# A change to a kernel

A Trainium2 kernel in raw Bass. Each change is traced through the code before it is run; then its result is given, and at the end why.

## The inputs

From the reference program:

~~~python
D_MODEL = 1024
BATCH = 1
SEQ = 256
DEPTH = 2
N_MIXERS = 2
DIFF_HEAD_DIM = 64
DIFF_HEADS = D_MODEL // (2 * DIFF_HEAD_DIM)
MOBA_HEAD_DIM = 64
MOBA_HEADS = D_MODEL // MOBA_HEAD_DIM
MOBA_BLOCK = 256
MOBA_TOPK = 3
Q_BLOCK = 128
MOBA_Q_CHUNK = 16
D_FF = 2816
N_EXPERTS = 8
TOP_K_EXPERTS = 2
D_EXPERT = 3584
NORM_EPS = 1e-6
SUBLN_EPS = 1e-5
N_DIFF_LAYERS = (DEPTH + 1) // 2
N_MOBA_LAYERS = DEPTH // 2
kernel_name = 'hybrid_diffattn_moba_moe_trunk'
_drawn_inputs = setup_inputs
def setup_inputs(seed: int = 0) -> dict:
    key = jax.random.key(seed)
    ks = jax.random.split(key, 18)
    D = D_MODEL
    nrm = jax.random.normal
    return {
        'x': nrm(ks[0], (BATCH, SEQ, D), jnp.float32),
        'norm_mix': 1.0 + 0.02 * nrm(ks[1], (DEPTH, D), jnp.float32),
        'norm_ffn': 1.0 + 0.02 * nrm(ks[2], (DEPTH, D), jnp.float32),
        'diff_w_qkv': nrm(ks[3], (N_DIFF_LAYERS, D, 3 * D), jnp.float32) * D ** -0.5,
        'diff_w_o': nrm(ks[4], (N_DIFF_LAYERS, D, D), jnp.float32) * D ** -0.5,
        'diff_lambda': 0.1 * nrm(ks[5], (N_DIFF_LAYERS, 4, DIFF_HEAD_DIM), jnp.float32),
        'diff_subln': 1.0 + 0.02 * nrm(ks[6], (N_DIFF_LAYERS, 2 * DIFF_HEAD_DIM), jnp.float32),
        'moba_w_qkv': nrm(ks[7], (N_MOBA_LAYERS, D, 3 * D), jnp.float32) * D ** -0.5,
        'moba_w_o': nrm(ks[8], (N_MOBA_LAYERS, D, D), jnp.float32) * D ** -0.5,
        'ffn_w_gate': nrm(ks[9], (N_DIFF_LAYERS, D, D_FF), jnp.float32) * D ** -0.5,
        'ffn_w_up': nrm(ks[10], (N_DIFF_LAYERS, D, D_FF), jnp.float32) * D ** -0.5,
        'ffn_w_down': nrm(ks[11], (N_DIFF_LAYERS, D_FF, D), jnp.float32) * D_FF ** -0.5,
        'moe_router': nrm(ks[12], (N_MOBA_LAYERS, D, N_EXPERTS), jnp.float32) * D ** -0.5,
        'moe_w_gate': nrm(ks[13], (N_MOBA_LAYERS, N_EXPERTS, D, D_EXPERT), jnp.float32) * D ** -0.5,
        'moe_w_up': nrm(ks[14], (N_MOBA_LAYERS, N_EXPERTS, D, D_EXPERT), jnp.float32) * D ** -0.5,
        'moe_w_down': nrm(ks[15], (N_MOBA_LAYERS, N_EXPERTS, D_EXPERT, D), jnp.float32) * D_EXPERT ** -0.5,
        'final_norm': 1.0 + 0.02 * nrm(ks[16], (D,), jnp.float32),
    }
def setup_inputs(seed=0):
    import zlib
    import numpy as np
    out = dict(_drawn_inputs(seed))
    spreads = {}
    factors = {}
    for name, (base, spread) in spreads.items():
        noise = np.random.default_rng([zlib.crc32(name.encode()), seed]).standard_normal(out[name].shape)
        drawn = base * np.exp(spread * noise) if base else spread * noise
        out[name] = __import__('jax').numpy.asarray(drawn.astype(out[name].dtype))
    for name, factor in factors.items():
        out[name] = (out[name] * factor).astype(out[name].dtype)
    return out
~~~

## The kernel

This version passes the check below. Parts that the changes do not touch are left out, as marked.

~~~python
import math
from contextlib import ExitStack
import numpy as np
import concourse.bass as bass
from concourse import mybir
F32 = mybir.dt.float32
F32R = mybir.dt.float32r
I32 = mybir.dt.int32
U32 = mybir.dt.uint32
ALU = mybir.AluOpType
ACT = mybir.ActivationFunctionType
AX = mybir.AxisListType
P = 128
GROUP = 512
RING = 7
# ... lines 16 to 18 left out
GS = 8
SLOT = GS * GROUP
BIG = 1e30
def trunk(nc, x, norm_mix, norm_ffn, diff_w_qkv, diff_w_o, diff_lambda, diff_subln, moba_w_qkv, moba_w_o,
          ffn_w_gate, ffn_w_up, ffn_w_down, moe_router, moe_w_gate, moe_w_up, moe_w_down, final_norm, out):
    _, T, D = x.shape
    TB = T // P
    KD = D // P
    FF = ffn_w_gate.shape[2]
    E, DE = moe_w_gate.shape[1], moe_w_gate.shape[3]
    W = 512
    NF = -(-FF // W)
    NE = DE // W
    FBW = W // P
    PAIRS = D // P
    UNITS = PAIRS * TB
    EPS, SUB_EPS, SUB = 1e-6, 1e-5, 1.0 - (0.8 - 0.6 * math.exp(0.0))
# ... lines 36 to 43 left out
    def rows(w, r, n):
        return w[0][r:r + n, :].rearrange("(g p) n -> p g n", p=P)
    QKV = [("qk", 0), ("v", 0), ("qk", 1), ("qk", 2), ("v", 1), ("qk", 3)]
# ... lines 47 to 51 left out
        for kind, j in QKV:
# ... lines 53 to 98 left out
    item_slot = {key: j for j, key in enumerate(item_slots)}
    PAIRED = [(0, 1)] + [(c, 2) for c in range(1, NE, 2)]
    IS = len(item_slots)
    AHEAD_SLOTS = 2
    SHIFT = IS - AHEAD_SLOTS
    assert NE % 2
    IG = GS * IS
    KINDS = "sbsbsbs"
    LAST = len(KINDS)
    FEW = P // 2
    BIG_AT = [i for i in range(LAST) if KINDS[i] == "b"]
# ... lines 110 to 115 stand in the diff
    UP_END = {item_slot["up", c, wide, wide - 1]: (c, wide) for c, wide in PAIRED}
    TURN_AFTER = {item_slot["gate", 1, 2, 0]: [0], item_slot["down", 0, 1, 0]: [1, 2]}
    TURN_AFTER.update({item_slot["down", c - 2, 1, 0]: [c] for c in range(3, NE)})
    SCATTER_AT = {item_slot["gate", 3, 2, 0]: (0, 2), item_slot["gate", 5, 2, 0]: (2, 4)}
    assert LAST == E - 1 and FEW_AT[0] == 0 and len(FEW_AT) == 5
    assert IS % RING == 0 and IG % HL == 0 and all(g == GS for _, g in slots[-RING:])
    assert NG % 4 == 0 and all(g % 4 == 0 for _, g in slots)
    with ExitStack() as ctx:
        def sb(name, shape, dt=F32, stack=ctx):
            return stack.enter_context(nc.sbuf_tensor(name, shape, dt))
        def sem(name):
            return ctx.enter_context(nc.semaphore(name))
# ... lines 128 to 134 left out
        ahead = [sb("ahead0", [P, SLOT], F32, early)]
# ... lines 136 to 150 left out
        rowbuf = sb("rowbuf", [P, TB, D])
        rt = sb("rt", [P, KD, E])
        ident = sb("ident", [P, P])
        ones = sb("ones", [P, P])
        before = sb("before", [P, P])
# ... lines 156 to 159 left out
        ssq = sb("ssq", [P, 2, TB])
        rstd = sb("rstd", [P, 2, TB])
# ... lines 162 to 179 left out
        val = sb("val", [P, TB, D], F32, attn)
        probs = sb("probs", [P, 2, 2, T], F32, attn)
        lam = probs[:, 0, 0, :].rearrange("p (a d) -> p a d", a=4)
        lam_prod = probs[:, 0, 1, 0:64]
        junk = sb("junk", [P, P], F32, attn)
        probsT = sb("probsT", [P, 2, 4, P], F32, attn)
        dist = sb("dist", [P, 3 * P], F32, attn)
# ... lines 187 to 195 stand in the diff
        ihi = sb("ihi", [P, KD, P], F32R)
        ilo = sb("ilo", [P, KD, P], F32R)
        few_in = resT[:, KD - 2:KD, :].rearrange("p c (k t) -> p (c k) t", t=FEW)
        diagonals = sb("diagonals", [P, 2, 2, TB, P])
        spare = diagonals[:, :, :, :, :].rearrange("p w a b n -> p (w a b n)")
        few_rows_of = spare[:, 0:W]
        spread = spare[:, W:W + T]
        squares_of = sb("squares_of", [P, D])
        few_hid = squares_of[:, :].rearrange("p (c k t) -> p c k t", k=FBW, t=P)
# ... lines 205 to 250 left out
        psA = ctx.enter_context(nc.psum_tensor("psA", [P, 2, W], F32))
        psB = ctx.enter_context(nc.psum_tensor("psB", [P, 2, W], F32))
        psY = ctx.enter_context(nc.psum_tensor("psY", [P, 4, W], F32))
        x_in = [sem(f"x_in{tb}") for tb in range(TB)]
        head_in = [sem(f"head_in{j}") for j in range(3)]
        gains_in = sem("gains_in")
        lam_in = sem("lam_in")
# ... lines 258 to 263 stand in the diff
        group_used = sem("group_used")
        ident_set = sem("ident_set")
        consts = sem("consts")
        scales_set = sem("scales_set")
# ... lines 268 to 271 left out
        ssq_done = sem("ssq_done")
        rstd_done = sem("rstd_done")
# ... lines 274 to 326 left out
        ihi_done = sem("ihi_done")
# ... lines 328 to 335 left out
        few_rows_set = sem("few_rows_set")
# ... lines 337 to 343 left out
        y_out = sem("y_out")
        scatter_mm = sem("scatter_mm")
        add_done = sem("add_done")
        m_silu = sem("m_silu")
        m_hid = sem("m_hid")
# ... lines 349 to 354 stand in the diff
        stored = sem("stored")
        block = ctx.enter_context(nc.Block())
        def repeat(ap, dim, n):
            layout = [list(d) for d in ap.ap]
# ... lines 359 to 361 left out
        def hid_of(c):
            return blocks(hidT, 2 * half_of(c), 2)
# ... lines 364 to 404 left out
        def out_row(tb):
            return blocks(resT, tb * KD // TB, KD // TB)
# ... lines 407 to 411 left out
        def ring_at(i, j):
            if not isinstance(i, int) or i:
                return (NS + SHIFT + j) % RING
            return (NS + (j if j < RING else j - AHEAD_SLOTS)) % RING
        def slot_landed(i, j):
            r = ring_at(i, j)
            last = max(s for s in range(NS) if s % RING == r)
            if isinstance(i, int) and i == 0:
                return full_at[last] + 16 * ((j if j < RING else j - AHEAD_SLOTS) // RING + 1)
            in_first = sum(1 for n in range(SHIFT) if (NS + n) % RING == r)
            return (i - 1) * (16 * IS // RING) + full_at[last] + 16 * (in_first + j // RING + 1)
        def used_at(i, m):
            return i * IG + (NG + m)
# ... lines 425 to 430 left out
        def hi_free(i, m):
            if m < HL:
                return used_at(0, GS * (RING + 1)) if i == BIG_AT[0] else used_at(i - 2, IG + m + 2 - HL)
            return used_at(i, m + 2 - HL)
        def hlo_at(i, c):
            return (i - few_before(i)) * NE + (c + 1)
        def ilo_at(i, k):
            return (i - few_before(i)) * KD + (k + 1)
        def few_at(i):
            return few_before(i) if isinstance(i, int) else i - len(BIG_AT)
        def y_parts(i):
# ... lines 442 to 447 stand in the diff
            return ap.rearrange("q (p g) -> q g p", p=P)
        def in_blocks(ap):
            return ap.rearrange("q (g p) -> q g p", p=P)
        def rows_of(i):
            return FEW if few(i) else P
# ... lines 453 to 457 left out
        PARTS = [(half, tb) for tb in range(TB) for half in range(2)]
# ... lines 459 to 470 left out
        def slot_bank(q):
            return psY[:, 2 + q, :]
# ... lines 473 to 475 left out
        def _(sp):
            for tb in range(TB):
                sp.dma_start(rowbuf[:, tb, :], x[0, tb * P:(tb + 1) * P, :]).then_inc(x_in[tb], 16)
            for s, (src, groups) in enumerate(slots):
                if s == 2:
                    sp.dma_start(lam, diff_lambda[0].partition_broadcast(P)).then_inc(lam_in, 16)
                    sp.dma_start(rt[:, :, :], moe_router[0].rearrange("(k p) e -> p k e", p=P)).then_inc(router_in, 16)
                if s >= RING:
                    sp.wait_ge(group_used, first_group[s - RING + 1])
                dst = ring[s % RING][:, 0:groups * GROUP]
                if s in paired:
                    dst = dst.rearrange("p (k a n) -> p k a n", a=2, n=T)
                    first = 0
                    if s == 0:
                        for j in range(3):
                            ks = slice(2 * j, 2 * j + 2)
                            for a in range(2):
                                sp.dma_start(dst[:, ks, a, :], src[:, ks, a, :]).then_inc(head_in[j], 16)
                        first = 6
                    for a in range(2):
                        sp.dma_start(dst[:, first:, a, :], src[:, first:, a, :]).then_inc(slot_full[s % RING], 16)
                else:
                    dst = dst.rearrange("p (k n) -> p k n", n=src.shape[2])
                    sp.dma_start(dst, src).then_inc(slot_full[s % RING], 16)
            used_past = sp.alloc_register("used_past")
            sp.reg_mov(used_past, NG + GS * (1 - RING))
            def load(i, j, dst, src):
                if is_ahead(i, j):
                    sp.dma_start(dst, src).then_inc(ahead_full[j - RING], 16)
                    return
# ... lines 506 to 511 stand in the diff
                    if first and j == RING:
                        sp.wait_ge(group_used, NG)
                    if first and j == RING + 1:
                        sp.wait_ge(logit_mm, 1)
                    if first and j == 2 * RING + AHEAD_SLOTS:
                        sp.reg_add(used_past, used_past, GS * AHEAD_SLOTS)
                    if kind == "down":
                        src = moe_w_down[0][e, c * W:(c + 1) * W, :]
                        if few(i) and c == 0:
                            src = src.rearrange("(h p g) n -> p h (g n)", p=P, g=2)
                        else:
                            src = src.rearrange("(p g) n -> p (g n)", p=P)
                    else:
                        w, rows = moe_w_gate if kind == "gate" else moe_w_up, D // wide
                        src = w[0][e, part * rows:(part + 1) * rows, c * W:(c + wide) * W].rearrange("(k p) n -> p k n", p=P)
# ... lines 527 to 533 stand in the diff
                e = sp.value_load(extra[0:1, 1 + i:2 + i], min_val=0, max_val=E - 1)
                item(i, e)
            n = n_items(sp)
# ... lines 537 to 547 stand in the diff
            def split_to(n):
                n = min(-(-n // lo_piece(n)) * lo_piece(n), NG)
                while split[0] < n:
                    m, size = split[0], hi_piece(split[0])
                    s, g = group_of[m]
                    if s == 0 and g < 6:
                        act.wait_ge(head_in[g // 2], 32)
                    elif s == 0 or g == 0:
                        act.wait_ge(slot_full[s % RING], full_at[s])
                    if m >= HL:
                        act.wait_ge(group_used, m + size - HL)
                    nc.scalar.copy(hi_of(m, size), part_of(ring, s, g, size)).then_inc(hi_done, size)
                    split[0] += size
            def squares(b, q):
# ... lines 562 to 567 left out
                part = raw_sq[q if b == 0 else min(q, 1)]
                nc.scalar.activation(part, blocks(resT, 2 * q, 2), ACT.Square, scale=D ** -0.5).then_inc(sq_done, 1)
            def normed_hi(b, q):
# ... lines 571 to 574 left out
                for a in range(2):
                    col = GAIN_ROW[NORM_OF[b]] + 2 * q + a
                    ins = nc.scalar.activation(xhi[:, 2 * q + a, :], raw_block(b, q)[:, a * T:(a + 1) * T], ACT.Copy,
                                               scale=gain_cols[:, col:col + 1])
                ins.then_inc(xhi_done, 1)
            def heads_hi(b, first, last):
                for q in range(first, last):
                    bank = turned(b, q)
                    act.wait_ge(turn_done, TURNS[b] + q + 1)
                    if b == 1:
                        ins = nc.scalar.activation(blocks(xhi, 2 * q, 2), bank, ACT.Copy,
                                                   scale=gain_cols[:, 4 * KD:4 * KD + 1])
# ... lines 587 to 589 left out
            def exps(layer, u):
                n = UNITS * layer + u
                keys = (u % TB + 1) * P
                for i in range(2):
                    act.wait_ge(min_done, 2 * n + i + 1)
                    ins = nc.scalar.activation(probs[:, u % 2, i, 0:keys], psY[:, i, 0:keys], ACT.Exp,
                                               scale=-1.0, bias=score_min[:, layer, u, i:i + 1],
                                               accum_out=prob_sum[:, layer, u, i:i + 1])
# ... lines 598 to 605 left out
            def head_square(u):
                pair, tb = u // TB, u % TB
                at = tb * 2 + pair % 2
# ... lines 609 to 611 left out
                nc.scalar.activation(junk[:, :], rowbuf[:, tb, pair * P:(pair + 1) * P], ACT.Square,
                                     accum_out=head_ssq[:, pair // 2, at:at + 1]).then_inc(o_ssq, 1)
# ... lines 614 to 620 left out
            def copy_values(layer, idx):
# ... lines 622 to 624 left out
                ps = psA if idx % 2 == 0 else psB
                for tb in range(TB):
                    ins = nc.scalar.activation(val[:, tb, half * W:(half + 1) * W], ps[:, tb, :], ACT.Copy,
                                               scale=rstd_all[:, T + tb:T + tb + 1])
# ... lines 629 to 641 left out
            for layer in range(2):
# ... lines 643 to 653 left out
                for t in range(STEPS):
# ... lines 655 to 676 left out
                    for s in ends[layer][t]:
                        kind, j = QKV[s - s0]
# ... lines 679 to 728 left out
            def gather_hi(i, q):
                act.wait_ge(gather_mm, 2 * i + (q + 1))
                for a in range(4):
                    k, col = 4 * q + a, GAIN_ROW[3] + 4 * q + a
                    if isinstance(i, int) and i == 0:
                        to, at = few_in[:, k, :], first_bank(q)[:, a * P:a * P + FEW]
                    elif few(i):
                        to, at = few_in[:, k, :], slot_bank(1)[:, a * P + q * FEW:a * P + (q + 1) * FEW]
                    else:
                        to, at = ihi[:, k, :], slot_bank(q)[:, a * P:(a + 1) * P]
                    ins = nc.scalar.activation(to, at, ACT.Copy, scale=gain_cols[:, col:col + 1])
                ins.then_inc(ihi_done, 1)
            def gather_few_rows(i):
                if few(i):
                    act.wait_ge(few_rows_mm, few_at(i))
                    nc.scalar.copy(few_rows_of, slot_bank(0)).then_inc(few_rows_set, 1)
            def hidden_hi(i, c):
                act.wait_ge(m_hidT, i * NE + (c + 1))
                nc.scalar.copy(hhi[:, :, place_of(c)], psB[:, half_of(c), :].rearrange("p (b t) -> p b t", t=P)).then_inc(m_hhi, 1)
            def few_hidden(i, n):
                c, wide = PAIRED[n]
                act.wait_ge(m_hidT, i * NE + (c + wide))
                nc.scalar.copy(few_hid[:, n % 2, 0:2 * wide, :],
                               psB[:, 1, 0:wide * FEW_HALF].rearrange("p (b t) -> p b t", t=P)).then_inc(m_hhi, wide)
            def raw_hi(first, n):
                nc.scalar.copy(T_part(0, first, n), blocks(resT, first, n)).then_inc(thi_done, n)
            def row_square(half, tb):
# ... lines 756 to 759 left out
                nc.scalar.activation(raw_sq[n % 2], row_bank(half, tb), ACT.Square, scale=D ** -0.5,
                                     accum_out=ssq[:, half, tb:tb + 1]).then_inc(sq_done, 1)
# ... lines 762 to 772 left out
            nc.scalar.copy(logitT[:, :], psA[0:2 * E, 0, 0:T]).then_inc(logitT_out, 1)
            act.wait_ge(rowT_mm, TB)
            nc.scalar.copy(rowbuf[:, :, 0:W], psY[:, 0:TB, :]).then_inc(rows_set, 1)
# ... lines 776 to 779 left out
            nc.scalar.copy(pos[:, TB, :], psB[:, 0, 0:E]).then_inc(pos_set, 1)
            act.wait_ge(pick_set, TB)
            nc.scalar.copy(pos[:, 0:TB, :], psA[:, 0, 0:TB * E].rearrange("p (b e) -> p b e", e=E)).then_inc(pos_set, 1)
            for q in range(2):
                gather_hi(0, q)
            def result(i):
                act.wait_ge(group_used, used_at(i, IG))
# ... lines 787 to 792 stand in the diff
                first = isinstance(i, int) and i == 0
                if first:
                    act.wait_ge(rs_set, 1)
                for n, (c, wide) in enumerate(PAIRED):
                    if first and n == 3:
                        act.wait_ge(spread_T_mm, 1)
                        nc.scalar.copy(row_and_weight[:, :, :, :].rearrange("p w a t -> p (w a t)"),
                                       psY[:, 2:4, :].rearrange("p b n -> p (b n)")).then_inc(spread_T_set, 1)
# ... lines 801 to 810 stand in the diff
                if not few(i + 1):
                    item_split(i + 1, AHEAD // 2, AHEAD)
            def expert(i):
                done = AHEAD
                for j in range(IS):
                    stop = min(GS * (j + 1) + AHEAD + 2, IG)
# ... lines 817 to 822 left out
                    if j in GATE_END:
                        act.wait_ge(group_used, used_at(i, GS * (j + 1)))
                        c, wide = GATE_END[j]
                        for d in range(c, c + wide):
                            nc.scalar.activation(in_blocks(hid_of(d)), by_block(psA[:, half_of(d), :]), ACT.Silu).then_inc(m_silu, 1)
                for q in range(2):
                    gather_hi(i + 1, q)
                result(i)
            for i in range(LAST):
                if few(i):
                    few_rows(i)
                else:
                    expert(i)
# ... lines 836 to 852 stand in the diff
            def link(ins):
                links[0] += 1
                ins.then_inc(chain_pool, 1)
                pool.wait_ge(chain_pool, links[0])
# ... lines 857 to 860 left out
            link(nc.gpsimd.memset(ident[:, :], 0.0))
            select(ident[:, :], 1.0, ALU.not_equal, 0, [[-1, P]], 1).then_inc(ident_set, 1)
# ... lines 863 to 881 left out
            nc.gpsimd.tensor_tensor(q_scale[:, 1, :], q_scale[:, 1, :], repeat(second_head[:, 0], 1, PAIRS),
                                    ALU.mult).then_inc(scales_set, 1)
            def root(norm, at):
                pool.wait_ge(norm_eps, norm + 1)
                nc.gpsimd.tensor_tensor(at, at, halfneg[:, 0:TB], ALU.pow).then_inc(norm_set, 1)
            root(0, rstd_all[:, T:T + TB])
            for q in range(4):
                pool.wait_ge(o_ssq, (q + 1) * UNITS // 4)
                at = head_rstd[:, q, :]
                link(nc.gpsimd.tensor_scalar(at, head_ssq[:, q, :], 1.0 / P, SUB_EPS, ALU.mult, ALU.add))
                nc.gpsimd.tensor_tensor(at, at, halfneg[:, 0:2 * TB], ALU.pow).then_inc(o_rstd, 1)
# ... lines 893 to 1006 left out
            def pick_rows(i):
                rows = rows_of(i)
# ... lines 1009 to 1022 left out
                tt(pick[:, :, 0:rows], equal[:, 0, :, 0:rows], equal[:, 1, :, 0:rows], ALU.add).then_inc(picks_set, 1)
            def spread_rows(i):
                pool.wait_ge(spread_T_set, 1)
                of = few_slot_at if few(i) else slot_at
                nc.gpsimd.tensor_copy(slot_now[:, :], of[:, i:i + 1] if isinstance(i, int) else of[:, bass.ds(i, 1)]).then_inc(slot_out, 1)
# ... lines 1028 to 1031 left out
                tt(same[:, :, :], same[:, :, :], weights_T, ALU.mult).then_inc(weighed, 1)
                pool.wait_ge(weighed, i + 1)
                if not isinstance(i, int) or i:
                    pool.wait_ge(scatter_mm, 4 * i)
                tt(spread, same[:, 0, :], same[:, 1, :], ALU.add).then_inc(spread_set, 1)
            pick_rows(1)
            for i in range(1, LAST):
                spread_rows(i - 1)
                pick_rows(i + 1)
            n = n_items(pool)
            with pool.Fori(LAST, n) as i:
                spread_rows(i - 1)
                pick_rows(i + 1)
# ... lines 1045 to 1054 stand in the diff
            links = [0]
            def link(ins):
                links[0] += 1
                ins.then_inc(chain_dve, 1)
                dve.wait_ge(chain_dve, links[0])
# ... lines 1060 to 1077 left out
            def heads_lo(b, first, last):
                for q in range(first, last):
                    bank = turned(b, q)
# ... lines 1081 to 1088 left out
            def add_block(bank, q, signal, n=1):
                r = blocks(resT, 2 * q, 2)
                nc.vector.tensor_tensor(r, bank, r, ALU.add).then_inc(signal, n)
# ... lines 1092 to 1113 left out
            def copy_qk(layer, idx):
# ... lines 1115 to 1118 left out
                ps = psA if idx % 2 == 0 else psB
# ... lines 1120 to 1337 left out
            for tb in range(TB):
                nc.vector.tensor_scalar(pick[:, tb, :].rearrange("p (a n) -> p a n", a=2), repeat(slotno[:, 0:FEW], 1, 2),
                                        psA[:, 0, tb * E:tb * E + 1], f(member[:, tb, 0:1]),
                                        ALU.is_equal, ALU.mult).then_inc(pick_set, 1)
# ... lines 1342 to 1345 left out
            def gather_lo(i, q, bank):
                dve.wait_ge(ihi_done, 2 * i + (q + 1))
                for a in range(4):
                    k, col = 4 * q + a, GAIN_ROW[3] + 4 * q + a
                    nc.vector.scalar_tensor_tensor(
                        out=ilo[:, k, :], in0=bank[:, a * P:(a + 1) * P], scalar=gain_cols[:, col:col + 1],
                        in1=f(ihi[:, k, :]), op0=ALU.mult, op1=ALU.subtract).then_inc(ilo_done, 1)
            def hidden_lo(i, c):
                dve.wait_ge(m_hhi, i * NE + (c + 1))
                nc.vector.tensor_tensor(hlo[:, :, place_of(c)], psB[:, half_of(c), :].rearrange("p (b t) -> p b t", t=P),
                                        f(hhi[:, :, place_of(c)]), ALU.subtract).then_inc(m_hlo, 1)
            def add_rows(i, first, last):
                for part in range(first, last):
                    half, tb = PARTS[part]
                    dve.wait_ge(scatter_mm, 4 * i + (part + 1))
                    r = rowbuf[:, tb, half * W:(half + 1) * W]
                    nc.vector.tensor_tensor(r, slot_bank(half), r, ALU.add).then_inc(add_done, 1)
            dve.wait_ge(norm_mm, 4)
            nc.vector.tensor_copy(rs_of_slot[:, :], psB[:, 1, 0:1]).then_inc(rs_set, 1)
            def few_rows(i):
                for n, (c, wide) in enumerate(PAIRED):
                    dve.wait_ge(m_silu, i * NE + (c + wide))
                    dve.wait_ge(group_used, used_at(i, GS * (item_slot["up", c, wide, wide - 1] + 1)))
                    up_, act_ = by_block(psB[:, 0, 0:wide * FEW_HALF]), in_blocks(few_act(n))
                    if isinstance(i, int) and i == 0:
                        nc.vector.scalar_tensor_tensor(out=act_, in0=up_, scalar=rs_of_slot[:, 0:1], in1=act_,
                                                       op0=ALU.mult, op1=ALU.mult).then_inc(m_hid, wide)
                        continue
# ... lines 1374 to 1379 stand in the diff
                    item_halve(i + 1, AHEAD // 2, AHEAD - 2, 2)
            def expert(i):
                gather_lo(i, 1, slot_bank(1))
                item_halve(i, AHEAD - 2, AHEAD, 2)
                done = AHEAD
                for j in range(IS):
                    stop = min(GS * (j + 1) + AHEAD, IG)
# ... lines 1387 to 1390 left out
                    if j in UP_END:
                        dve.wait_ge(group_used, used_at(i, GS * (j + 1)))
                        c, wide = UP_END[j]
                        for d in range(c, c + wide):
                            dve.wait_ge(m_silu, i * NE + (d + 1))
                            nc.vector.tensor_tensor(in_blocks(hid_of(d)), by_block(psB[:, half_of(d), :]), in_blocks(hid_of(d)),
                                                    ALU.mult).then_inc(m_hid, 1)
                    if j in SCATTER_AT:
                        add_rows(i - 1, *SCATTER_AT[j])
            for i in range(LAST):
                if few(i):
                    few_rows(i)
                else:
                    expert(i)
# ... lines 1405 to 1422 stand in the diff
            def three(ps, xh, xl, wh, wl, start, stop, shared=False):
                mm(ps, xh, wh, start=start, stop=False, skip_group_check=shared)
                mm(ps, xh, wl, start=False, stop=False, skip_group_check=shared)
                return mm(ps, xl, wh, start=False, stop=stop, skip_group_check=shared)
            def turn_heads(b, first, last):
                for q in range(first, last):
                    if q < 2:
                        pe.wait_ge(v_done, 2 * ATTN.index(b) + 2)
# ... lines 1431 to 1450 left out
            def spread_norm(norm):
                pe.wait_ge(norm_diag, norm + 1)
                mm(psY[:, 3, 0:T], ones[:, :], hidT[:, 3, :], start=True, stop=True).then_inc(spread_mm, 1)
            def cols_group(s, g, b, ps):
# ... lines 1455 to 1461 left out
                ins.then_inc(group_used, 1)
# ... lines 1463 to 1473 left out
            def qkv_group(layer, idx, g):
                kind, j = QKV[idx]
                if g == 0 and idx >= 2:
                    last, at = QKV[idx - 2]
# ... lines 1478 to 1530 left out
            def turn_probs(layer, u):
# ... lines 1532 to 1538 left out
                at = 0
# ... lines 1540 to 1687 left out
            def gather_rows(i, q):
                if q == 0:
                    pe.wait_ge(normed_set, 1)
                    pe.wait_ge(picks_set, i)
                    if not isinstance(i, int) or i >= 2:
                        pe.wait_ge(add_done, 4 * (i - 1))
                if few(i):
                    if q == 0:
                        for tb in range(TB):
                            for half in range(2):
                                ins = mm(slot_bank(0)[half * FEW:(half + 1) * FEW, :], pick[:, tb, 0:FEW],
                                         normed[:, tb, half * W:(half + 1) * W], start=tb == 0, stop=tb == TB - 1)
                        ins.then_inc(few_rows_mm, 1)
                    else:
                        pe.wait_ge(few_rows_set, few_at(i))
                        for a in range(4):
                            ins = nc.tensor.transpose(slot_bank(1)[:, a * P:(a + 1) * P], few_rows_of[:, a * P:(a + 1) * P],
                                                      ident[:, :])
                        ins.then_inc(gather_mm, 2)
                else:
                    for tb in range(TB):
                        for k in range(4 * q, 4 * q + 4):
                            ins = mm(slot_bank(q)[:, (k % 4) * P:(k % 4 + 1) * P], normed[:, tb, k * P:(k + 1) * P], pick[:, tb, :],
                                     start=tb == 0 and k % 4 == 0, stop=tb == TB - 1, skip_group_check=True)
                    ins.then_inc(gather_mm, 1)
            def spread_T():
                pe.wait_ge(diagonals_set, 1)
                for what in range(2):
                    for a in range(2):
                        for tb in range(TB):
                            at = (a * TB + tb) * P
                            ins = mm(psY[:, 2 + what, at:at + P], ones[:, :], diagonals[:, what, a, tb, :], start=True, stop=True)
                ins.then_inc(spread_T_mm, 1)
            def scatter(i, first, last):
                pe.wait_ge(y_out, 2 * i + 2)
                pe.wait_ge(spread_set, i + 1)
                if first:
                    pe.wait_ge(add_done, 4 * i + first)
                for half, tb in PARTS[first:last]:
                    cs = slice(tb * P, (tb + 1) * P)
                    if few(i):
                        rows = slice(half * FEW, (half + 1) * FEW)
                        s_, y = spread[rows, cs], y_parts(i)[0][rows, :]
                    else:
                        s_, y = spread[:, cs], y_parts(i)[half]
                    mm(slot_bank(half), s_, y, start=True, stop=True).then_inc(scatter_mm, 1)
            def hidden_turn(i, c):
                pe.wait_ge(m_hid, i * NE + (c + 1))
# ... lines 1736 to 1738 left out
            def few_turn(i, n):
                c, wide = PAIRED[n]
                pe.wait_ge(m_hid, i * NE + (c + wide))
                for fb in range(2 * wide):
                    ins = nc.tensor.transpose(psB[:, 1, fb * P:(fb + 1) * P], few_act(n)[:, fb * P:(fb + 1) * P], ident[:, :])
                ins.then_inc(m_hidT, wide)
            def few_products(i, j):
                kind, c, wide, part = item_slots[j]
                raw = ahead[j - RING] if is_ahead(i, j) else ring[ring_at(i, j)]
                if kind == "gate" and c and part == 0:
                    pe.wait_ge(m_silu, i * NE + c)
                if kind == "down" and c == 0 and (not isinstance(i, int) or i):
# ... lines 1751 to 1763 stand in the diff
                    at = raw[:, g * GROUP:(g + 1) * GROUP]
                    if kind == "down":
                        k, half = g // 2, g % 2
                        if c == 0:
                            x = few_hid[:, 0, k % 2, k // 2 * FEW:(k // 2 + 1) * FEW]
                        else:
                            x = few_hid[:, (c + 1) // 2 % 2, k, (c + 1) % 2 * FEW:((c + 1) % 2 + 1) * FEW]
                        ins = mm(psY[half * FEW:(half + 1) * FEW, 0, :], x, at, start=c == 0 and k == 0,
                                 stop=c == NE - 1 and k == FBW - 1)
                    elif wide == 1:
                        ps = psA if kind == "gate" else psB
# ... lines 1775 to 1777 left out
                    else:
                        ps, k, half = psA if kind == "gate" else psB, part * KD // 2 + g // 2, g % 2
                        ins = mm(ps[half * FEW:(half + 1) * FEW, 0, :], few_in[:, k, :], at, start=k == 0, stop=k == KD - 1)
                    if g % 2:
                        ins.then_inc(group_used, 2)
            def item_slot_products(i, j):
                kind, c, wide, part = item_slots[j]
                if kind == "gate" and c and part == 0:
                    pe.wait_ge(m_silu, i * NE + c)
                if kind == "up" and c and part == 0:
                    pe.wait_ge(m_hlo, hlo_at(i, c - 1))
                if kind == "down" and c == 0:
                    pe.wait_ge(y_out, 2 * i)
                if kind == "down":
                    pe.wait_ge(m_hlo, hlo_at(i, c))
                for g in range(GS):
# ... lines 1794 to 1804 left out
                    else:
# ... lines 1806 to 1808 left out
                        ps = (psA if kind == "gate" else psB)[:, half, :]
                        ins = three(ps, ihi[:, k, :], ilo[:, k, :], wh, wl, k == 0, k == KD - 1)
                    if g % 2:
                        ins.then_inc(group_used, 2)
# ... lines 1813 to 1818 left out
            for tb in range(TB):
                ins = mm(psB[:, 1, 0:1], pick[:, tb, :], rstd[:, 0, tb:tb + 1], start=tb == 0, stop=tb == TB - 1)
            ins.then_inc(norm_mm, 1)
            def expert(i):
                for j in range(IS):
                    if j in SCATTER_AT:
                        scatter(i - 1, *SCATTER_AT[j])
# ... lines 1826 to 1841 stand in the diff
            for i in range(LAST):
                if few(i):
                    few_rows(i)
                else:
                    expert(i)
# ... lines 1847 to 1859 stand in the diff
    import concourse.bacc as bacc
    from concourse.bass_utils import run_bass_kernel_spmd
    nc = bacc.Bacc("TRN2", target_bir_lowering=False, num_devices=1)
    arrays, args = {}, []
    for name in _INS:
        a = np.ascontiguousarray(inputs[name])
        arrays[f"in_{name}"] = a
        args.append(nc.dram_tensor(f"in_{name}", a.shape, mybir.dt.from_np(a.dtype), kind="ExternalInput").ap())
    args.append(nc.dram_tensor("out", inputs["x"].shape, F32, kind="ExternalOutput").ap())
    trunk(nc, *args)
    return run_bass_kernel_spmd(nc, [arrays], core_ids=[0]).results[0]["out"]
~~~

## The check

Each version is built for the chip and then run in the instruction-level simulator with its race detector on. The run must end, and the outputs must be finite and agree with the reference within bounds. A version can fail by a data race, a semaphore race, a deadlock, NaN or inf, wrong values, a read of memory that it has not written, or a refusal by the build. The simulator fills memory that was never written with NaN and refuses most reads of bytes that still belong to an earlier tile. The race detector takes semaphore waits and drains, with what follows from them, as order. Queue order serves between TensorE's matmuls and transposes, except in the row-tile case below; on another engine it does not order a compute instruction's write after an earlier compute instruction's read, whatever the distance. It also counts as data races, when nothing orders them, two engines on one PSUM bank and 32-partition quadrant, reads included; two matmuls from different row tiles of one tiling mode into one bank and quadrant; and two Pool instructions in which different Q7 cores both read or both write the same 16 partitions, the cores being counted from each operand's start partition. A wait on an engine's compute instruction covers its earlier compute instructions. Most reads of SBUF or PSUM bytes last written under another tensor's name are refused, padding included.

## Change 1, to the kernel above

~~~diff
--- before.py
+++ after.py
@@ -110,6 +110,8 @@
     FEW_AT = [i for i in range(E) if i not in BIG_AT]
     FEW_HALF = W // 2
     MAX_ITEMS = E + 5
+    END_GATHER = [item_slot["gate", 5, 2, 0], item_slot["down", 3, 1, 0]]
+    SUM_AT = [item_slot["gate", 5, 2, 1], item_slot["up", 5, 2, 0], item_slot["up", 5, 2, 1], item_slot["down", 4, 1, 0]]
     BIG_GATHER = [GS * (IS - 2), GS * (IS - 1) + 2]
     FEW_GATHER = [GS * (IS - 3), GS * (IS - 2)]
     GATE_END = {item_slot["gate", c, wide, wide - 1]: (c, wide) for c, wide in PAIRED}
@@ -187,9 +189,9 @@
         rstd_all = sb("rstd_all", [P, T + TB], F32, attn)
         attn.close()
         hidT = sb("hidT", [P, FBW, T])
-        gain = hidT[:, :, :].rearrange("p b n -> p (b n)")
         early = ExitStack()
         ahead.append(sb("ahead1", [P, SLOT], F32, early))
+        gain = ahead[1][:, 0:D]
         early.close()
         hhi = sb("hhi", [P, FBW, T], F32R)
         hlo = sb("hlo", [P, FBW, T], F32R)
@@ -258,6 +260,7 @@
         gain_in = sem("gain_in")
         router_in = sem("router_in")
         slot_full = [sem(f"slot_full{r}") for r in range(RING)]
+        piece_full = [sem(f"piece_full{k}") for k in range(FBW - 1)]
         ahead_full = [sem(f"ahead_full{a}") for a in range(AHEAD_SLOTS)]
         hi_done = sem("hi_done")
         lo_done = sem("lo_done")
@@ -349,6 +352,7 @@
         m_hidT = sem("m_hidT")
         m_hhi = sem("m_hhi")
         m_hlo = sem("m_hlo")
+        ssq_next = sem("ssq_next")
         out_gained = sem("out_gained")
         out_first = sem("out_first")
         out_rows = sem("out_rows")
@@ -442,6 +446,12 @@
             if few(i):
                 return [blocks(resT, 4, 2)]
             return [out_row(0)[:, half * W:(half + 1) * W] for half in range(2)]
+        def scatters(i):
+            if not isinstance(i, int):
+                return {item_slot[kind, 3, 2, 0]: (2 * a, 2 * a + 2) for a, kind in enumerate(("gate", "up"))}
+            return SCATTER_AT
+        def sum_bank(half, tb):
+            return ((psY[:, 1, :], psA[:, 1, :]), (slot_bank(0), psA[:, 0, :]))[tb][half]
         def few_act(n):
             return blocks(hidT, n % 2 * 2, 2)[:, 0:PAIRED[n][1] * FEW_HALF]
         def by_block(ap):
@@ -506,6 +516,12 @@
                 sp.wait_ge(group_used, used_past)
                 sp.dma_start(dst, src).then_inc(slot_full[ring_at(i, j)], 16)
                 sp.reg_add(used_past, used_past, GS)
+            def load_pieces(i, j, dst, src):
+                sp.wait_ge(group_used, used_past)
+                for k in range(FBW):
+                    landed = piece_full[k] if k < FBW - 1 else slot_full[ring_at(i, j)]
+                    sp.dma_start(dst[:, k * D:(k + 1) * D], src[:, k * D:(k + 1) * D]).then_inc(landed, 16)
+                sp.reg_add(used_past, used_past, GS)
             def item(i, e):
                 for j, (kind, c, wide, part) in enumerate(item_slots):
                     first = isinstance(i, int) and i == 0
@@ -527,7 +543,10 @@
                     dst = (ahead[j - RING] if is_ahead(i, j) else ring[ring_at(i, j)])[:, :]
                     if len(src.shape) == 3:
                         dst = dst.rearrange("p (k n) -> p k n", n=src.shape[2])
-                    load(i, j, dst, src)
+                    if j == IS - 1 and not isinstance(i, int):
+                        load_pieces(i, j, dst, src)
+                    else:
+                        load(i, j, dst, src)
             item(0, 0)
             sp.wait_ge(table_set, 1)
             for i in range(1, LAST):
@@ -537,11 +556,11 @@
             with sp.Fori(LAST, n) as i:
                 e = sp.value_load(extra[0:1, bass.ds(i + 1, 1)], min_val=0, max_val=E - 1)
                 item(i, e)
+            sp.dma_start(gain, final_norm.partition_broadcast(P)).then_inc(gain_in, 16)
             for tb in range(TB):
-                sp.wait_ge(out_first, tb + 1)
                 sp.wait_ge(out_rows, tb + 1)
-                sp.dma_start(out[0, tb * P:(tb + 1) * P, :], out_row(tb)).then_inc(stored, 16)
-            sp.wait_ge(stored, 16 * TB)
+                sp.dma_start(out[0, tb * P:(tb + 1) * P, W:D], out_row(tb)[:, W:D]).then_inc(stored, 16)
+            sp.wait_ge(stored, 16 * 2 * TB)
         @block.scalar
         def _(act):
             split = [0]
@@ -787,6 +806,9 @@
                 if not isinstance(i, int) or i:
                     act.wait_ge(scatter_mm, 4 * i)
                 parts = y_parts(i)
+                if not isinstance(i, int):
+                    nc.scalar.copy(parts[0][:, 0:FEW_HALF], psY[:, 0, 0:FEW_HALF]).then_inc(y_out, 1)
+                    return
                 for half, part in enumerate(parts):
                     nc.scalar.copy(part, psY[:, 0 if few(i) else half, :]).then_inc(y_out, 2 // len(parts))
             def few_rows(i):
@@ -801,10 +823,16 @@
                     act.wait_ge(group_used, used_at(i, GS * (item_slot["gate", c, wide, wide - 1] + 1)))
                     nc.scalar.activation(in_blocks(few_act(n)), by_block(psA[:, 0, 0:wide * FEW_HALF]), ACT.Silu,
                                          scale=rs_of_slot[:, 0:1] if first else 1.0).then_inc(m_silu, wide)
+                    if not isinstance(i, int) and n == 3:
+                        for q in range(2):
+                            gather_hi(i + 1, q)
                     few_hidden(i, n)
-                gather_few_rows(i + 1)
-                for q in range(2):
-                    gather_hi(i + 1, q)
+                    if not isinstance(i, int) and n == 2:
+                        gather_few_rows(i + 1)
+                if isinstance(i, int):
+                    gather_few_rows(i + 1)
+                    for q in range(2):
+                        gather_hi(i + 1, q)
                 if not few(i + 1):
                     item_split(i + 1, 0, AHEAD // 2)
                 result(i)
@@ -836,17 +864,17 @@
             n = n_items(act)
             with act.Fori(LAST, n) as i:
                 few_rows(i)
-            act.dma_start(gain, final_norm.partition_broadcast(P)).then_inc(gain_in, 16)
-            for part, (half, tb) in enumerate(PARTS):
-                act.wait_ge(add_done, 4 * n + (part - 3))
-                cs = slice(half * W, (half + 1) * W)
-                nc.scalar.activation((spare if tb else squares_of)[:, cs], rowbuf[:, tb, cs], ACT.Square, scale=D ** -0.5,
-                                     accum_out=ssq[:, half, tb:tb + 1]).then_inc(ssq_done, 1)
+            for tb in range(TB):
+                act.wait_ge(scatter_mm, 4 * n + (2 * tb - 3))
+                nc.scalar.activation(squares_of[:, tb * W:(tb + 1) * W], sum_bank(0, tb), ACT.Square, scale=D ** -0.5,
+                                     accum_out=ssq[:, 0, tb:tb + 1]).then_inc(ssq_done, 1)
             for tb in range(TB):
                 act.wait_ge(rstd_done, tb + 1)
                 act.wait_ge(out_gained, tb + 1)
                 part = out_row(tb)[:, 0:W]
                 nc.scalar.activation(part, part, ACT.Copy, scale=rstd[:, 1, tb:tb + 1]).then_inc(out_first, 1)
+                act.wait_ge(out_first, tb + 1)
+                act.dma_start(out[0, tb * P:(tb + 1) * P, 0:W], part).then_inc(stored, 16)
         @block.gpsimd
         def _(pool):
             links = [0]
@@ -1045,10 +1073,9 @@
             spread_rows(n - 1)
             for tb in range(TB):
                 at = rstd[:, 1, tb:tb + 1]
-                pool.wait_ge(ssq_done, 2 * tb + 1)
-                link(nc.gpsimd.tensor_scalar(at, ssq[:, 0, tb:tb + 1], EPS, None, ALU.add))
-                pool.wait_ge(ssq_done, 2 * tb + 2)
-                link(tt(at, at, ssq[:, 1, tb:tb + 1], ALU.add))
+                pool.wait_ge(ssq_done, tb + 1)
+                pool.wait_ge(ssq_next, tb + 1)
+                link(nc.gpsimd.tensor_scalar(at, ssq[:, 0, tb:tb + 1], ssq[:, 1, tb:tb + 1], EPS, ALU.add, ALU.add))
                 tt(at, at, halfneg[:, 0:1], ALU.pow).then_inc(rstd_done, 1)
         @block.vector
         def _(dve):
@@ -1374,6 +1401,10 @@
                     nc.vector.tensor_tensor(act_, up_, act_, ALU.mult).then_inc(m_hid, wide)
                     if n in (1, 2):
                         add_rows(i - 1, 2 * n - 2, 2 * n)
+                if not isinstance(i, int):
+                    dve.wait_ge(group_used, used_at(i, IG))
+                    dve.wait_ge(scatter_mm, 4 * i)
+                    nc.vector.tensor_copy(y_parts(i)[0][:, FEW_HALF:W], psY[:, 0, FEW_HALF:W]).then_inc(y_out, 1)
                 if not few(i + 1):
                     gather_lo(i + 1, 0, slot_bank(0))
                     item_halve(i + 1, 0, AHEAD // 2)
@@ -1405,18 +1436,24 @@
             n = n_items(dve)
             with dve.Fori(LAST, n) as i:
                 few_rows(i)
-            for part, (half, tb) in enumerate(PARTS):
-                dve.wait_ge(scatter_mm, 4 * n + (part - 3))
-                ps, r = psA[:, half, :] if tb else psY[:, 2 + half, :], rowbuf[:, tb, half * W:(half + 1) * W]
-                nc.vector.tensor_tensor(r, ps, r, ALU.add).then_inc(add_done, 1)
+            def square(tb):
+                dve.wait_ge(scatter_mm, 4 * n + (2 * tb - 2))
+                bank = sum_bank(1, tb)
+                nc.vector.tensor_tensor_reduce(out=rowbuf[:, tb, W:D], in0=bank, in1=bank, scale=1.0 / D, scalar=0.0,
+                                               op0=ALU.mult, op1=ALU.add, accum_out=ssq[:, 1, tb:tb + 1]).then_inc(ssq_next, 1)
+            def gained(tb):
+                nc.vector.tensor_tensor(out_row(tb)[:, 0:W], sum_bank(0, tb), gain[:, 0:W], ALU.mult).then_inc(out_gained, 1)
+            def scaled(tb):
+                dve.wait_ge(rstd_done, tb + 1)
+                nc.vector.scalar_tensor_tensor(out=out_row(tb)[:, W:D], in0=sum_bank(1, tb), scalar=rstd[:, 1, tb:tb + 1],
+                                               in1=gain[:, W:D], op0=ALU.mult, op1=ALU.mult).then_inc(out_rows, 1)
+            square(0)
             dve.wait_ge(gain_in, 16)
-            dve.wait_ge(add_done, 4 * n)
-            for tb in range(TB):
-                nc.vector.tensor_tensor(out_row(tb)[:, 0:W], rowbuf[:, tb, 0:W], gain[:, 0:W], ALU.mult).then_inc(out_gained, 1)
-            for tb in range(TB):
-                dve.wait_ge(rstd_done, tb + 1)
-                nc.vector.scalar_tensor_tensor(out=out_row(tb)[:, W:D], in0=rowbuf[:, tb, W:D], scalar=rstd[:, 1, tb:tb + 1],
-                                               in1=gain[:, W:D], op0=ALU.mult, op1=ALU.mult).then_inc(out_rows, 1)
+            gained(0)
+            square(1)
+            scaled(0)
+            gained(1)
+            scaled(1)
         @block.tensor
         def _(pe):
             mm = nc.tensor.matmul
@@ -1751,13 +1788,19 @@
                     pe.wait_ge(y_out, 2 * i)
                 if kind == "down":
                     pe.wait_ge(m_hhi, i * NE + (c + 1))
+                pieces = j == IS - 1 and not isinstance(i, int)
                 if is_ahead(i, j):
                     pe.wait_ge(ahead_full[j - RING], 16)
-                else:
+                elif not pieces:
                     pe.wait_ge(slot_full[ring_at(i, j)], slot_landed(i, j))
                 for g in range(GS):
                     m = GS * j + g
-                    if m in FEW_GATHER:
+                    if pieces and g % 2 == 0:
+                        if g // 2 < FBW - 1:
+                            pe.wait_ge(piece_full[g // 2], 16 * (i - (LAST - 1)))
+                        else:
+                            pe.wait_ge(slot_full[ring_at(i, j)], slot_landed(i, j))
+                    if isinstance(i, int) and m in FEW_GATHER:
                         gather_rows(i + 1, FEW_GATHER.index(m))
                     if j == 0 and g % 4 == 0:
                         pe.wait_ge(ihi_done, 2 * i + g // 4 + 1)
@@ -1826,16 +1869,30 @@
                     item_slot_products(i, j)
                     for c in TURN_AFTER.get(j, []):
                         hidden_turn(i, c)
+            def start_sum(i, part):
+                half, tb = PARTS[part]
+                if part == 0:
+                    pe.wait_ge(add_done, 4 * i)
+                elif part == 2:
+                    pe.wait_ge(few_rows_set, few_at(i + 1))
+                elif part == 3:
+                    pe.wait_ge(m_hid, i * NE + NE)
+                mm(sum_bank(half, tb), ident[:, :], rowbuf[:, tb, half * W:(half + 1) * W], start=True, stop=False,
+                   skip_group_check=True)
             def few_rows(i):
                 turns = {item_slot["gate", 1, 2, 0]: 0}
                 for n in range(1, len(PAIRED)):
                     turns[item_slot["down", max(PAIRED[n][0] - 2, 0), 1, 0]] = n
                 for j in range(IS):
-                    if j in SCATTER_AT:
+                    if j in scatters(i):
                         if not isinstance(i, int) or i:
-                            scatter(i - 1, *SCATTER_AT[j])
+                            scatter(i - 1, *scatters(i)[j])
                         elif SCATTER_AT[j][0]:
                             spread_T()
+                    if not isinstance(i, int) and j in END_GATHER:
+                        gather_rows(i + 1, END_GATHER.index(j))
+                    if not isinstance(i, int) and j in SUM_AT:
+                        start_sum(i, SUM_AT.index(j))
                     few_products(i, j)
                     if j in turns:
                         few_turn(i, turns[j])
@@ -1847,13 +1904,12 @@
             n = n_items(pe)
             with pe.Fori(LAST, n) as i:
                 few_rows(i)
-            pe.wait_ge(ihi_done, 2 * n + 2)
             pe.wait_ge(spread_set, n)
             pe.wait_ge(y_out, 2 * n)
             for half, tb in PARTS:
-                ps, rows = (psA if tb else psY[:, 2:4, :])[:, half, :], slice(half * FEW, (half + 1) * FEW)
-                mm(ps, spread[rows, tb * P:(tb + 1) * P], y_parts(n - 1)[0][rows, :], start=True,
-                   stop=True).then_inc(scatter_mm, 1)
+                rows = slice(half * FEW, (half + 1) * FEW)
+                mm(sum_bank(half, tb), spread[rows, tb * P:(tb + 1) * P], y_parts(n - 1)[0][rows, :], start=False, stop=True,
+                   skip_group_check=True).then_inc(scatter_mm, 1)
 _INS = ["x", "norm_mix", "norm_ffn", "diff_w_qkv", "diff_w_o", "diff_lambda", "diff_subln", "moba_w_qkv", "moba_w_o",
         "ffn_w_gate", "ffn_w_up", "ffn_w_down", "moe_router", "moe_w_gate", "moe_w_up", "moe_w_down", "final_norm"]
 def kernel(**inputs):
~~~

### Trace

1. Hunks in order.
 - `END_GATHER`, `SUM_AT`: slot indices for loop items.
 - `gain` moves from `hidT` to `ahead[1][:, 0:D]`.
 - New semaphores `piece_full` (3) and `ssq_next`.
 - `scatters(i)` moves the second scatter of a loop item to `up 3`; `sum_bank` names psY bank 1, psA bank 1, slot_bank(0) = psY bank 2, psA bank 0.
 - `load_pieces`: the last slot of a loop item arrives in four DMAs.
 - SP loads `gain` and stores only the W:D half; ACT stores the 0:W half.
 - ACT `result` copies half of psY bank 0 in the loop; the gather copies move earlier; the final squares read `sum_bank(0, tb)`.
 - Pool adds both `ssq` columns in one `tensor_scalar`.
 - DVE copies the other half of psY bank 0 in the loop; the tail becomes `square`, `gained`, `scaled`.
 - PE waits for pieces, gathers earlier, preloads rowbuf into the sum banks with `start_sum`, and accumulates the last scatter on them.

2. `gain`. `ahead1` has 4096 fp32 per partition, and `early.close()` gives its bytes to later tensors, so the first 4 KiB coincide with `hhi` ([P, 4, 256], 4 KiB) if the allocator reuses them in order. Can `hhi` still be in use when SP writes? Big items are 1, 3 and 5; few items go through `few_hid`. With NE = 7 there are 7 gate, 7 up and 7 down slots, so IS = 21. The last loads of item n-1 wait on `used_past`, deep inside that item, so all PE work of item 5 is complete, and PE had waited on `m_hhi`/`m_hlo`. The write is under the name `ahead1`, as are the reads after `dve.wait_ge(gain_in, 16)`. This closes.

3. Pieces. `dst[:, k * D:(k + 1) * D]` for k = 0..3 covers 4 x 1024 = 4096 = SLOT. PE group g reads columns 512g, so groups 2k and 2k+1 lie in piece k. At i = 7, `16 * (i - (LAST - 1))` = 16; at i = 8 it is 32. Each semaphore has one DMA per item, and the next item's load waits on `used_past`, past the use of the former. Piece 3 alone signals `slot_full`, 16 as before. No partial count can be mistaken. Closed.

4. Loop ordering on PE and ACT. Can PE block? The second scatter at `up 3` part 0 waits `add_done >= 4(i-1)+2`, from DVE's n = 1 adds, which need only the scatter at `gate 3`. DVE's n = 2 adds follow `up 3` part 1. The exact slot order is in omitted lines; `TURN_AFTER` is consistent with gate 5 after up 3. At `gate 5`, `gather_rows(i + 1, 0)` needs `add_done >= 4i`, which those adds provide. ACT does `gather_few_rows(i + 1)` after `few_hidden(i, 2)`, so `few_rows_set` arrives without needing anything later from PE. For i = 7, `few_at(8)` = 5: items 2, 4, 6, 7, 8. `gather_hi` then waits on the transposes at `down 3`, issued after all gate/up products; a wait on them covers the earlier reads of `few_in`. No cycle is seen.

5. Sum banks on PE. Part 0 waits `add_done >= 4i`, so rowbuf holds items 0..i-1. Part 2 waits for ACT's read of slot_bank(0). Part 3 waits `m_hid >= i*NE + NE`, which DVE raises only after `m_silu`, so ACT's reads of psA bank 0 are over. In the last item nothing overwrites these banks afterwards, the has_written bits are set by `start=True`, and `start=False` adds. Before the final K = 64 matmuls, PE waits `y_out >= 2n`, behind `group_used` of the whole item, so the K = 128 matmuls are complete. Each sum bank receives a fixed `half`, hence one row tile. Closed on order.

6. The split result. In the loop ACT runs:
 `act.wait_ge(group_used, used_at(i, IG))`, `act.wait_ge(scatter_mm, 4 * i)`, then `nc.scalar.copy(parts[0][:, 0:FEW_HALF], psY[:, 0, 0:FEW_HALF])`.
 DVE runs the same two waits and then `nc.vector.tensor_copy(y_parts(i)[0][:, FEW_HALF:W], psY[:, 0, FEW_HALF:W])`.
 FEW_HALF is 256 and W is 512, so psY[:, 0, :] is one 2 KiB bank. ACT reads columns 0..255 and DVE columns 256..511, both on all 128 partitions, hence the same bank in all four quadrants. Is anything between them? The waits release both at the same PE event. Neither waits on the other's `y_out` increment, and their earlier instructions give only older order: ACT's `few_hidden(i, 3)` comes after DVE's `m_hid`, but DVE's copy comes after that `m_hid` too. At i = 7, the first loop item, both wait for the end of item 7 and `scatter_mm >= 28`. The Trainium skill's PSUM page says that two engines on one bank and quadrant collide, ScalarE read against VectorE read and disjoint columns included. The race rule counts it. SBUF destinations are disjoint, and PE's wait for `2i + 2` needs both increments, so the count is sound; the bank conflict remains.

7. The tail. ACT squares `sum_bank(0, 0)` = psY bank 1 after `scatter_mm >= 4n - 3`. DVE's `gained(0)` reads the same bank after `square(0)` and `gain_in`. No `ssq_done` wait stands before it, and `rstd_done` comes only later, in `scaled(0)`. This is a second unordered read pair. For tb = 1, `gained(1)` follows `scaled(0)`, whose `rstd_done >= 1` covers only ACT's first square, so ACT's read of slot_bank(0) is a third.

8. New operands. `tensor_tensor_reduce(... in0=bank, in1=bank ...)` takes psA for both inputs. The PSUM page allows a VectorE instruction one PSUM tensor input; a second reads as zeros without an error on the chip. That would make `ssq[:, 1]` zero and the scale wrong, in the tail. Whether the builder refuses it is not shown; the page describes it as running silently, so a refusal is not counted on. Pool's `tensor_scalar` has only SBUF operands and waits for both `ssq_done` and `ssq_next`. ACT's store waits on its own `out_first`; SP's final count 16 * 2 * TB matches two stores per block.

9. Ranking. The two-engine read of psY bank 0 holds on every schedule and is met first, at the end of loop item 7. The unordered reads in `gained` follow in the tail, as does the double PSUM operand, which would give wrong values or, if the builder guards it, a refusal ahead of everything. On the printed lines, a PSUM bank conflict reported as a data race is the forecast.

Verdict before the run: it fails with a data race (chance of passing: 4 in 100).

### Result

The version was refused by the build.

~~~text
AssertionError: custom_op TENSOR_TENSOR_REDUCE: in0 and in1 are both PSUM; copy one to SBUF first
  line 1925, in kernel: trunk(nc, *args)
  line 1080, in trunk: @block.vector
  line 1450, in _: square(0)
  line 1442, in square: nc.vector.tensor_tensor_reduce(out=rowbuf[:, tb, W:D], in0=bank, in1=bank, scale=1.0 / D, scalar=0.0,
~~~

## Trying a fix

Step 8 found it: `square(0)` passes psA bank 1 as both `in0` and `in1`, hence "both PSUM". `square` must copy one input to SBUF; rowbuf is free by then. The patch also orders the bank reads that steps 6 and 7 name.

~~~diff
--- before.py
+++ after.py
@@ -1405,4 +1405,5 @@
                     dve.wait_ge(group_used, used_at(i, IG))
                     dve.wait_ge(scatter_mm, 4 * i)
+                    dve.wait_ge(y_out, 2 * i + 1)
                     nc.vector.tensor_copy(y_parts(i)[0][:, FEW_HALF:W], psY[:, 0, FEW_HALF:W]).then_inc(y_out, 1)
                 if not few(i + 1):
@@ -1440,7 +1441,9 @@
                 dve.wait_ge(scatter_mm, 4 * n + (2 * tb - 2))
                 bank = sum_bank(1, tb)
-                nc.vector.tensor_tensor_reduce(out=rowbuf[:, tb, W:D], in0=bank, in1=bank, scale=1.0 / D, scalar=0.0,
+                link(nc.vector.tensor_copy(rowbuf[:, tb, W:D], bank))
+                nc.vector.tensor_tensor_reduce(out=rowbuf[:, tb, 0:W], in0=bank, in1=rowbuf[:, tb, W:D], scale=1.0 / D, scalar=0.0,
                                                op0=ALU.mult, op1=ALU.add, accum_out=ssq[:, 1, tb:tb + 1]).then_inc(ssq_next, 1)
             def gained(tb):
+                dve.wait_ge(ssq_done, tb + 1)
                 nc.vector.tensor_tensor(out_row(tb)[:, 0:W], sum_bank(0, tb), gain[:, 0:W], ALU.mult).then_inc(out_gained, 1)
             def scaled(tb):
~~~

Only one input stays in PSUM, and `link` orders the copy before its read. Both rowbuf halves are dead once `scatter_mm` passes. DVE waits for `y_out` 2i + 1, which needs ACT's copy, and for `ssq_done`, which ACT raises without needing anything later from DVE, so no cycle arises. The risks are `chain_dve`'s count, likely static, the reuse of the `ahead1` bytes, and the slot order in left-out lines. A pass is likelier than not. Chance of passing: 70 in 100.

The patched version passed the check.

The run confirms the three edits together; it was on the simulator, not on a chip. The patch cures the fault. Its cost is one more VectorE copy per row block, and the two engines' overlap on psY bank 0 and on each `sum_bank(0, tb)`. The waits on `y_out` and `ssq_done` were not tested alone. The forecast guessed at left-out lines for the count of `chain_dve`, the reuse of the `ahead1` bytes and the slot order.

## Why change 1 failed

The builder's rule decides: this two-input VectorE operation may not take both tensor inputs from PSUM. The Trainium skill's PSUM page gives the same limit for a VectorE instruction, at most one PSUM tensor input, but describes a second one as read as zeros with no error; this builder asserts on it instead.

In the kernel before the change, `nc.vector.tensor_tensor(r, ps, r, ALU.add)` had one input in PSUM and `r` in SBUF, and ScalarE squared `rowbuf`.

The trace in hindsight. Step 8 found the operand: `in0=bank, in1=bank` "takes psA for both inputs". It then set the refusal aside ("so a refusal is not counted on"), because the page describes silent zeros, and that says nothing of what a builder checks. Step 9 did allow for "a refusal ahead of everything", yet put the race first. The illegal operand is plain in the printed line, and the check lists a refusal by the build among its failures.

The races of steps 6 and 7 were never reported, since no program was built. By the check's rule on one PSUM bank and quadrant, reads included, they do follow from the printed lines. In the patched version VectorE's copy out of psY bank 0 waits for ScalarE's `y_out`, and `gained(tb)` waits for `ssq_done`, so none of the three pairs of reads is left unordered. As these waits went in together with the operand's repair, no run shows the races themselves.

To carry over. When a change leaves sums in PSUM, count the PSUM tensor inputs of each VectorE instruction that now reads them; one bank passed as both `in0` and `in1` counts as two. Weigh a possible refusal of an operand before any race, because a version that is not built reports no race.
